# A change to a kernel

A Trainium2 kernel in raw Bass. Each change is traced through the code before it is run; then its result is given, and at the end why.

## The inputs

From the reference program:

~~~python
D_MODEL = 1024
BATCH = 1
SEQ = 128
DEPTH = 1
DEC_BATCH = 1
DEC_SEQ = 512
PAST_LEN = 128
GRID_W = 64
NA_HEADS = 8
NA_HEAD_DIM = 64
NA_WIDTH = NA_HEADS * NA_HEAD_DIM
NA_KH = 8
NA_KW = 16
NA_QB = 16
NA_KB = NA_QB + NA_KW
NA_SCALE = NA_HEAD_DIM ** -0.5
Q_BLOCK = 128
M_HEADS = 4
M_DK = 128
M_DV = 128
M_WIDTH = M_HEADS * M_DV
M_CHUNK = 128
M_SCALE = M_DK ** -0.5
M_F_BIAS_LO = 3.0
M_F_BIAS_HI = 6.0
CONV_WIDTH = 512
CONV_K = 3
D_FF = ((8 * D_MODEL // 3 + 255) // 256) * 256
N_BRANCH = 3
N_MOD = 6
EPS = 1e-6
NEG = -1e30
SPLITS = ([NA_WIDTH] * 3
          + [M_HEADS * M_DK, M_HEADS * M_DK, M_WIDTH, M_WIDTH, 2 * M_HEADS, 2 * M_HEADS]
          + [CONV_WIDTH] * 3
          + [N_BRANCH * D_MODEL])
D_IN = sum(SPLITS)
SPLIT_IDX = np.cumsum(SPLITS)[:-1].tolist()
kernel_name = 'hybrid_na_mlstm_conv_diffusion_step'
~~~

The reference program's inputs, by name, type and shape:

~~~text
x_prompt: float32 [1, 128, 1024]
x_sample: float32 [1, 512, 1024]
c: float32 [1, 1024]
cache_k: float32 [1, 1, 8, 128, 64]
cache_v: float32 [1, 1, 8, 128, 64]
state_C: float32 [1, 1, 2, 4, 128, 128]
state_n: float32 [1, 1, 2, 4, 128]
state_m: float32 [1, 1, 2, 4]
c_ctx: float32 [1024]
w_ada: float32 [1, 1024, 6144]
b_ada: float32 [1, 6144]
g_pre_mix: float32 [1, 1024]
g_post_mix: float32 [1, 1024]
g_pre_ffn: float32 [1, 1024]
g_post_ffn: float32 [1, 1024]
w_in: float32 [1, 1024, 8208]
b_gate: float32 [1, 3072]
m_b_i: float32 [1, 2, 4]
m_b_f: float32 [1, 2, 4]
na_rpb: float32 [1, 8, 15, 31]
m_norm_g: float32 [1, 512]
conv_w: float32 [1, 3, 512]
w_br_na: float32 [1, 512, 1024]
w_br_m: float32 [1, 512, 1024]
w_br_cv: float32 [1, 512, 1024]
w_out: float32 [1, 1024, 1024]
w_ffn_gate: float32 [1, 1024, 2816]
w_ffn_up: float32 [1, 1024, 2816]
w_ffn_down: float32 [1, 2816, 1024]
~~~

## The kernel

This version passes the check below. Parts that the changes do not touch are left out, as marked.

~~~python
import concourse.bass as bass
from concourse import mybir
from contextlib import ExitStack
F32 = mybir.dt.float32
F32R = mybir.dt.float32r
ALU = mybir.AluOpType
ACT = mybir.ActivationFunctionType
X = mybir.AxisListType.X
P = 128
D = 1024
KD = D // P
CTX, LAT = 128, 512
T = LAT + CTX
HT = T // 2
TT = T // P
EPS = 1e-6
HEADS, DH = 8, 64
GRID, ROWS = 64, LAT // 64
QB, KB, KW = 16, 32, 16
NQB = GRID // QB
KSTART = [min(max(j * QB - KW // 2, 0), GRID - KB) for j in range(NQB)]
# ... lines 22 to 25 left out
CH = LAT // P
RW = 36
FF = 2816
FK = FF // P
UW = 256
BIG = 1e30
ROOM = 212832
NA_SCALE = DH ** -0.5
# ... lines 34 to 43 stand in the diff
    for i in range(4):
        u += [ada(1, i), ada(0, i)]
    u.append(("v", 0, KD, 512))
    for p in range(2):
        u += [("q", p, KD, UW), ("k", p, KD, UW)]
    for kind in ("mq", "mk"):
        for p in range(2):
            u.append((kind, p, KD, UW))
    u.append(("mv", 0, KD, 512))
# ... lines 53 to 71 stand in the diff
        u += [("fg", i, KD, UW), ("fu", i, KD, UW)]
    for c in range(2):
        for i in range(6):
            u.append(("down", (c, i), DOWN_TILES[i], 512))
    return u
UNITS = weight_units()
BLOCKS_HELD = 4
FIRST_ADA = 8
def parts_of(n):
    kind, _, kc, w = UNITS[n]
    if n < FIRST_ADA:
        return 0
    return 1 if kind == "mif" else kc * w // 1024
BLOCKS = [(n, p) for n in range(len(UNITS)) for p in range(parts_of(n))]
BLOCK_OF = {np_: b for b, np_ in enumerate(BLOCKS)}
def block_shape(b):
    kind, _, kc, w = UNITS[BLOCKS[b][0]]
    if kind == "br":
        return 4, UW
    if kind in ("v", "mv", "out", "down"):
        return 2, 512
    return KD, P
UNIT_OF = {(k, w): n for n, (k, w, _, _) in enumerate(UNITS)}
NA_UNITS = ([("lat", hp, j) for hp in (0, 1) for j in range(NQB)] + [("ctx", 0, 0)]
            + [("lat", hp, j) for hp in (2, 3) for j in range(NQB)] + [("ctx", 1, 0)])
ML_UNITS = []
# ... lines 98 to 100 left out
for st in range(CH):
    for dr in range(2):
        for hp in range(2):
            ML_UNITS.append((st if dr == 0 else CH - 1 - st, dr, hp, st == 0, st == CH - 1))
# ... lines 105 to 111 stand in the diff
    def group(kind, unit, *what, bank=None):
        g = len(groups)
        groups.append(dict(kind=kind, unit=unit, what=what, eng=drain_engine(kind, what),
                           bank=g % 4 if bank is None else bank))
        plan.append(("group", g))
        return g
    def tiles(n):
        kind = UNITS[n][0]
# ... lines 120 to 123 left out
    def use(n, *parts):
        split_to(BLOCK_OF[n, parts[0]] + BLOCKS_HELD)
        for p in parts:
            plan.append(("use", BLOCK_OF[n, p]))
    def split_to(end):
        while ahead[0] < min(end, len(BLOCKS)):
# ... lines 130 to 147 stand in the diff
            if UNITS[n][:2] == ("cc", 0) and j == 0:
                plan.append(("mstat",))
            if UNITS[n][:2] == ("cx", 0) and j == 0:
# ... lines 151 to 164 left out
    for step, t in (("xsq", 0), ("xsq", 1), ("xsq", 2), ("xturn", 0), ("xsq", 3), ("xturn", 1), ("xsq", 4),
                    ("xturn", 2), ("xturn", 3), ("xturn", 4)):
# ... lines 167 to 190 left out
    while UNITS[n][0] != "out":
        kind, which = UNITS[n][0], UNITS[n][1]
        if kind != "ada":
# ... lines 194 to 199 left out
            if kind == "mv":
                for t in range(TT):
                    for j in range(4):
# ... lines 203 to 209 left out
                        else:
                            group("mv", n, t)
                        if t == TT - 1:
# ... lines 213 to 223 stand in the diff
                for s in range(N + 2):
                    side += [[("na", 0, s)], [("na", 1, s)]]
        if kind == "cx" and which == 0:
# ... lines 227 to 230 left out
            for c in range(TT):
                side.append([("hm", 0, c)])
        if kind == "mo" and which == 1:
# ... lines 234 to 239 stand in the diff
        for t in range(TT):
            if j == 3:
                group("out", UNIT_OF[("out", (0,))], 0, t, bank=t)
# ... lines 243 to 267 left out
        group(k, UNIT_OF[(k, i)], f, h, bank=(4 if k == "fu" else 0) + 2 * h + f)
# ... lines 269 to 283 left out
    for i in range(1, FK // 2):
        rounds.append(len(plan))
        for k in ("fg", "fu"):
            m = UNIT_OF[(k, i)]
            last = (k, i) == ("fu", FK // 2 - 1)
# ... lines 289 to 312 left out
PLAN, GROUPS, _rounds = make_plan()
# ... lines 314 to 319 left out
def drains(eng, g):
    return sum(1 for x in GROUPS[:g + 1] if x["eng"] == eng)
def last_user(bank, g):
    prev = [i for i in range(g) if GROUPS[i]["bank"] == bank]
# ... lines 324 to 336 stand in the diff
    kind, which = UNITS[n][:2]
    parts = [s for s in PLAN if s[0] == "part"]
    return "part", 1 + max(i for i, (_, k, c, t, j) in enumerate(parts)
# ... lines 340 to 345 stand in the diff
    k0, c0 = 0, 0
    if kind == "ada":
        return "w_ada", 0, which[0] * D + which[1] * P
    if kind in ("v", "mv"):
# ... lines 350 to 356 left out
    if kind in ("fg", "fu"):
# ... lines 358 to 360 left out
    if kind == "mif":
        return "w_in", 0, C_MIF
    return "w_in", 0, dict(q=C_NAQ, k=C_NAK, mq=C_MQ, mk=C_MK, mo=C_MO, cc=C_CC, cx=C_CX,
# ... lines 364 to 379 stand in the diff
        ctx.enter_context(nc.sbuf_tensor("whole", [P, ROOM // 4], F32))
        def at(name, shape, offset, dt=F32):
            size = 4
            for n in shape[1:]:
                size *= n
            assert offset + size <= ROOM, name
            return nc.alloc_sbuf_tensor_at(name, shape, dt, offset=base + offset)
        def chain(start, *items):
            got = []
            for name, shape, dt in items:
                got.append(at(name, shape, start, dt))
                size = 4
                for n in shape[1:]:
                    size *= n
                start += (size + 31) // 32 * 32
            return got, start
        (raw, w_hi, w_lo, h_hi, h_lo), R0 = chain(
# ... lines 397 to 406 stand in the diff
        mask_na = cst[:, 384:480].rearrange("p (y k) -> p y k", y=3)
        sel = cst[:, 480:736].rearrange("p (c m) -> p c m", c=2)
        (naq, nak, vtok, kct, bm, braw, sx, pt), _e = chain(
# ... lines 410 to 412 left out
        MQ = ROOM - 10240 * 3 - 10336
        assert _e <= MQ, _e
        (mq, mk, mv, att), _ = chain(
            MQ, ("mq", [P, MH, T], F32), ("mk", [P, MH, T], F32), ("mv", [P, TT, MH, 129], F32),
            ("att", [P, 4, T], F32))
# ... lines 418 to 421 left out
        ada0 = at("ada0", [P, FIRST_ADA, KD * UW], ROOM - FIRST_ADA * KD * UW * 4)
# ... lines 423 to 429 left out
        MG = _e - 5120 - 20480
        cu = at("cu", [P, 2, T], MG)
        t1 = at("t1", [P, 2, T], MG + 5120)
        ib = at("ib", [RW, T], R1 + 20480 * 2 + 2048)
        lf = at("lf", [RW, T], R1 + 20480 * 2 + 2048 + 2560)
        st = [at(f"stat{i}", [RW, T], R1 + 2560 * i) for i in range(7)]
# ... lines 436 to 444 stand in the diff
        h32 = at("h32", [P, 2, KD, P], _e)
        (ff, sg, y2, yb, yb_junk), _e = chain(
            R1 + 20480 + 8192, ("ff", [P, FK, T], F32), ("sg", [P, 4, HT], F32),
            ("y2", [P, TT, 512], F32), ("yb", [P, 2, 512], F32), ("yb_junk", [P, 512], F32))
        assert _e <= ROOM
        ps = ctx.enter_context(nc.psum_tensor("ps", [P, 8, 512], F32))
        A = [ps[:, 4 + i, :] for i in range(4)]
        def sem(name):
            return ctx.enter_context(nc.semaphore(name))
        def sems(names):
            return [sem(n) for n in names.split()]
        const_in, cols_in, kc_in, gb_in = sems("const_in cols_in kc_in gb_in")
        ada_in = [sem(f"ada_in{i}") for i in range(FIRST_ADA)]
        x_in = [sem(f"x_in{t}") for t in range(TT)]
# ... lines 459 to 465 stand in the diff
        act_order, dve_order, pool_order = sems("act_order dve_order pool_order")
        cond_zero, cond_rd = sems("cond_zero cond_rd")
        x_sq, x_rstd, x_nrm, x_tr = sems("x_sq x_rstd x_nrm x_tr")
        xt_dve, xt_act = sems("xt_dve xt_act")
        mod_in, h_aff, h_hid, h_lod = sems("mod_in h_aff h_hid h_lod")
        bias_rd, bias_zero, mv_ones = sems("bias_rd bias_zero mv_ones")
        na_sc, na_add, na_max, na_exp, na_prob, na_tr, na_pt, na_pv, na_out = sems(
            "na_sc na_add na_max na_exp na_prob na_tr na_pt na_pv na_out")
        f_neg, f_exp, f_ln, s_exp_in, s_exp, nat_rd, ms_tr, ms_rd, m_fin = sems(
            "f_neg f_exp f_ln s_exp_in s_exp nat_rd ms_tr ms_rd m_fin")
        ml_a, ml_dm, ml_e, ml_kw, ml_st, ml_b, ml_tmp, ml_c, ml_h = sems(
            "ml_a ml_dm ml_e ml_kw ml_st ml_b ml_tmp ml_c ml_h")
        conv_rd, bo_hid, bo_lod, merged_add = sems("conv_rd bo_hid bo_lod merged_add")
        mo_rd, hm_sq, hm_rstd, hm_nrm, hm_tr, hm_out = sems("mo_rd hm_sq hm_rstd hm_nrm hm_tr hm_out")
# ... lines 480 to 482 left out
        stored, c_out = sem("stored"), sems("c_out0 c_out1")
# ... lines 484 to 488 left out
        def wait_release(eng, b, rnd=0):
            kind, value = RELEASE[b]
            eng.wait_ge(dict(gemm=gemm_done, part=part_done, first=first_done)[kind], value + GROUPS_A_ROUND * rnd)
        def wait_lo(eng, b, rnd=0):
            eng.wait_ge(lo_done, hi_ready(b) + BLOCKS_HELD * rnd)
# ... lines 494 to 496 left out
        def weight(buf, n, k, f=0):
            kind = UNITS[n][0]
            if kind == "br":
                return block_of(buf, BLOCK_OF[n, 0])[:, k, f * P:(f + 1) * P]
            if kind in ("v", "mv", "out", "down"):
                per = block_shape(BLOCK_OF[n, 0])[0]
                return block_of(buf, BLOCK_OF[n, k // per])[:, k % per, :]
            return block_of(buf, BLOCK_OF[n, f])[:, k, :]
# ... lines 505 to 512 stand in the diff
        def _(sp):
# ... lines 514 to 520 stand in the diff
            def load_x(t):
                if t >= 2:
                    sp.wait_ge(x1_rd, t - 1)
                src = a["x_sample"][0, tok(t), :] if t < CH else a["x_prompt"][0]
                sp.dma_start(xb[:, t % 2, :], src).then_inc(xb_in[t % 2], 16)
            for t in range(TT):
                src = a["x_sample"][0, tok(t), :] if t < CH else a["x_prompt"][0]
                sp.dma_start(xt[:, t, :], src).then_inc(x_in[t], 16)
                if t == 0:
                    sp.dma_start(cst[:, :], a["consts"]).then_inc(const_in, 16)
            for i in range(4):
                for j in (2 * i, 2 * i + 1):
                    sp.dma_start(ada0[:, j, :], a["w_first"][j]).then_inc(ada_in[j], 16)
                load(i)
            sp.dma_start(kct[:, :, :], a["cache_k"]).then_inc(kc_in, 16)
            for step in PROGRAM:
# ... lines 537 to 544 left out
                elif step[0] == "na_end":
                    g = gid("kout", 0)
                    sp.wait_ge(dve_drain, drains("V", g))
# ... lines 548 to 552 left out
                elif step[0] == "kc":
                    sp.wait_ge(gemm_done, gid("ada_row", (0, 3)) + 1)
                    load_bias(sp, br0_in, 0)
                elif step[0] == "ml" and step[1] == 1 and ML_UNITS[step[2]][0] == CH:
                    n = step[2]
                    _, dr, hp, _, _ = ML_UNITS[n]
                    sp.wait_ge(ml_c, n + 1)
                    sp.dma_start(out["C"][0, 0, dr, 2 * hp:2 * hp + 2].rearrange("h d e -> d h e"),
# ... lines 561 to 566 stand in the diff
                    load_x(1)
                elif step[0] == "resid" and step[1] + 2 < TT:
                    load_x(step[1] + 2)
                elif step[0] == "final":
                    t = step[1]
                    sp.wait_ge(fin_rd, t + 1)
                    dst = out["ys"][0, tok(t), :] if t < CH else out["yp"][0]
                    sp.dma_start(dst, x1[:, t, :]).then_inc(stored, 16)
            sp.wait_ge(m_fin, 1)
            sp.dma_start(out["m"][0, 0, 0, :].rearrange("(h o) -> h o", o=1), small[0:4, 40:41]).then_inc(stored, 16)
            sp.dma_start(out["m"][0, 0, 1, :].rearrange("(h o) -> h o", o=1), small[32:36, 40:41]).then_inc(stored, 16)
            for s in c_out:
                sp.wait_ge(s, 64)
            sp.wait_ge(stored, 16 * (2 + TT + 2))
        @block.gpsimd
        def _(pool):
            seen = [0]
            def link(ins):
                seen[0] += 1
                ins.then_inc(pool_order, 1)
                pool.wait_ge(pool_order, seen[0])
# ... lines 588 to 613 left out
            for step in PROGRAM:
# ... lines 615 to 623 left out
                elif step[0] == "vout":
                    for t in range(CH):
                        pool.wait_ge(act_drain, drains("A", gid("v", 0, t)))
                        pool.dma_start(vline[tok(t), :], vst[:, t, :]).then_inc(v_out, 16)
                    pool.wait_ge(v_out, 16 * CH)
                    for j in range(NQB):
                        for c in range(2):
                            src = bass.AP(vline.tensor, (4 * c * GRID + KSTART[j]) * 512,
                                          [[GRID * 512, 4], [512, KB], [1, 512]])
                            pool.dma_start(vtok[:, 2 * j + c, :], src).then_inc(v_in, 16)
# ... lines 634 to 637 left out
                        pool.wait_ge(bias_rd, 3 * (hp + 1))
                        load_bias(pool, br_in, hp + 1)
                elif step[0] == "mstat":
# ... lines 641 to 654 stand in the diff
                    pool.wait_ge(act_drain, drains("A", step[1]))
                    v = mo[:, 2 * UNITS[x["unit"]][1] + f, half(h)]
                    nc.gpsimd.tensor_scalar(v, v, 0.5, 0.5, ALU.mult, ALU.add).then_inc(mo_rd, 1)
# ... lines 658 to 673 left out
                elif step[0] == "final":
# ... lines 675 to 678 left out
                    rstd(v, v, 1, D).then_inc(z_rstd, 1)
        @block.scalar
        def _(act):
            seen = [0]
            def link(ins):
                seen[0] += 1
                ins.then_inc(act_order, 1)
                act.wait_ge(act_order, seen[0])
# ... lines 687 to 694 stand in the diff
                act.wait_ge(gemm_done, last_group + 1)
                act.wait_ge(*ready)
                for k in range(4):
                    nc.scalar.activation(bo_hi[:, k, :], src[:, k, :], ACT.Copy).then_inc(bo_hid, 1)
            def first_ff_hi(t):
                act.wait_ge(gemm_done, gid("fu", FK // 2 - 1, 1, 0 if t in FIRST_DOWN[0] else 1) + 1)
                act.wait_ge(dve_drain, drains("V", gid("fu", 0, 1, 1)))
                n = DOWN_TILES[0]
                nc.scalar.activation(h_hi[:, 0:n, tok(t)], ff[:, 0:n, tok(t)], ACT.Copy).then_inc(ffs_hi, 1)
            def ff_hi(o):
                kc, k0 = DOWN_TILES[o % 6], DOWN_FIRST[o % 6]
                if o < 2:
                    act.wait_ge(gemm_done, gid("fu", FK // 2 - 1, 1, 1) + 1)
# ... lines 708 to 714 left out
            def drain(g, rnd=0):
# ... lines 716 to 720 left out
                bank = ps[:, x["bank"], 0:HT]
                if kind == "q":
# ... lines 723 to 727 left out
                    src = bank[:, 0:(r1 - r0) * GRID].rearrange("p (r j c) -> p j r c", j=NQB, c=QB)
# ... lines 729 to 759 left out
                elif kind == "gate":
# ... lines 761 to 767 left out
                    nc.scalar.activation(gt[:, f, half(h)], bank, ACT.Tanh, scale=0.5,
                                         bias=half_bg[:, t:t + 1]).then_inc(act_drain, 1)
                elif kind == "mo":
                    f, h = x["what"]
                    act.wait_ge(gemm_done, g + 1)
                    act.wait_ge(ml_h, len(ML_UNITS))
# ... lines 774 to 780 stand in the diff
                    act.wait_ge(gemm_done, g + 1 + GROUPS_A_ROUND * rnd)
                    if which:
                        act.wait_ge(dve_drain, drains("V", gid("fu", which - 1, f, h)) + DRAINS_A_ROUND * rnd)
                    nc.scalar.activation(sg[:, 2 * f + h, :], bank, ACT.Silu).then_inc(act_drain, 1)
                elif kind in ("out", "down"):
                    c, t = x["what"]
                    full = ps[:, x["bank"], :]
# ... lines 788 to 799 left out
            for step in PROGRAM:
# ... lines 801 to 810 left out
                elif step[0] == "xsq":
                    t = step[1]
                    act.wait_ge(x_in[t], 16)
                    nc.scalar.activation(junk[:, :], xt[:, t, :], ACT.Square,
                                         accum_out=small[:, t:t + 1]).then_inc(x_sq, 1)
# ... lines 816 to 820 left out
                                         ACT.Copy).then_inc(xt_act, 1)
                elif step[0] == "down_unit":
                    if step[1] < 11:
# ... lines 824 to 831 stand in the diff
                    drain(step[1])
                elif step[0] == "hsplit":
                    for k in (2 * step[1], 2 * step[1] + 1):
                        act.wait_ge(h_aff, k + 1)
                        nc.scalar.activation(h_hi[:, k, :], xnt[:, k, :], ACT.Copy).then_inc(h_hid, 1)
                elif step[0] == "na":
                    _, sub, s = step
                    if sub == 0 and s < len(NA_UNITS):
# ... lines 840 to 844 left out
                        for i in range(m):
                            v = sx[:, b, i, :] if lat else sx[:, b, i // 2, (i % 2) * CTX:(i % 2 + 1) * CTX]
                            ins = nc.scalar.activation(v, v, ACT.Exp, bias=small[:, 16 + i:17 + i],
                                                       accum_out=small[:, 20 + i:21 + i])
# ... lines 849 to 867 left out
                elif step[0] == "ml":
                    _, sub, n = step
                    ch, dr, hp, first, last = ML_UNITS[n]
# ... lines 871 to 889 left out
                elif step[0] == "out_split":
                    _, k0, k1 = step
# ... lines 892 to 897 left out
                elif step[0] == "square2":
                    t = step[1]
                    act.wait_ge(x1_rd, t + 1)
                    nc.scalar.activation(junk2[:, :], x1[:, t, :], ACT.Square,
                                         accum_out=small[:, 8 + t:9 + t]).then_inc(x1_sq, 1)
# ... lines 903 to 917 left out
        def _(dve):
            seen = [0]
            def link(ins):
                seen[0] += 1
                ins.then_inc(dve_order, 1)
                dve.wait_ge(dve_order, seen[0])
            def split_low(b, rnd=0):
                dve.wait_ge(hi_done, hi_ready(b) + BLOCKS_HELD * rnd)
# ... lines 926 to 931 stand in the diff
                    nc.vector.tensor_tensor(bo_lo[:, k, :], src[:, k, :], bo_hi[:, k, :].bitcast(F32),
                                            ALU.subtract).then_inc(bo_lod, 1)
            def ff_lo(o):
                kc, k0 = DOWN_TILES[o % 6], DOWN_FIRST[o % 6]
# ... lines 936 to 940 left out
            def drain(g, rnd=0):
# ... lines 942 to 946 left out
                full = ps[:, x["bank"], :]
                bank = full[:, 0:HT]
                if kind in ("out", "down"):
                    c, t = x["what"]
                    cnd = 0 if t < CH else 1
# ... lines 952 to 957 stand in the diff
                dve.wait_ge(gemm_done, g + 1 + GROUPS_A_ROUND * rnd)
                if kind == "kout":
                    nc.vector.tensor_copy(sx[:, 0, :, :].rearrange("p a k -> p (a k)")[:, 0:512], full).then_inc(dve_drain, 1)
                elif kind == "mif":
# ... lines 962 to 964 left out
                    nc.vector.tensor_scalar(lf[:, half(h)], bank[64:64 + RW], gbias[:, 1:2], None,
                                            ALU.add).then_inc(dve_drain, 1)
                elif kind == "cx":
                    f, h = x["what"]
                    dve.wait_ge(act_drain, drains("A", gid("cc", which, f, h)))
# ... lines 970 to 981 left out
                elif kind == "br":
# ... lines 983 to 988 left out
                    dve.wait_ge(dve_drain, drains("V", g))
                    if b == 2:
                        nc.vector.tensor_copy(mg, v).then_inc(merged_add, 1)
                    else:
                        nc.vector.tensor_tensor(mg, mg, v, ALU.add).then_inc(merged_add, 1)
                elif kind == "ada_pair":
                    i = which[1]
                    v = mod[:, 0:2, 2 * i:2 * i + 2, :]
                    bc = cols[:, R_BADA:R_BADA + 16].rearrange("p (m k) -> p m k", m=2)[:, :, 2 * i:2 * i + 2]
                    nc.vector.tensor_tensor(v, full[:, 0:8].rearrange("p (m k c) -> p m k c", m=2, k=2),
                                            bc.unsqueeze(3).to_broadcast([P, 2, 2, 2]), ALU.add).then_inc(dve_drain, 1)
                    dve.wait_ge(dve_drain, drains("V", g))
                    v = mod[:, 0, 2 * i:2 * i + 2, :]
# ... lines 1002 to 1030 stand in the diff
                    tile = ff[:, 2 * which + f, half(h)] if isinstance(rnd, int) else \
                        ff[:, :, :].rearrange("p k t -> p (k t)")[:, bass.ds((2 * which + f) * T + h * HT
                                                                             + rnd * (2 * T), HT)]
                    nc.vector.tensor_tensor(tile, bank, sg[:, 2 * f + h, :], ALU.mult).then_inc(dve_drain, 1)
# ... lines 1035 to 1037 left out
            for step in PROGRAM:
                if step[0] == "ff_loop":
                    with dve.Fori(0, FF_ROUNDS) as rnd:
                        for s in FF_BODY:
                            if s[0] == "split":
                                split_low(s[1], rnd)
# ... lines 1044 to 1051 stand in the diff
                    nc.vector.tensor_scalar(xt[:, t, :], xt[:, t, :], small[:, 8 + t:9 + t], None,
                                            ALU.mult).then_inc(x_nrm, 1)
                elif step[0] == "xturn":
# ... lines 1055 to 1057 left out
                                          ).then_inc(xt_dve, 1)
                elif step[0] == "down_unit":
                    if step[1] < 11:
# ... lines 1061 to 1067 stand in the diff
                elif step[0] == "group":
                    drain(step[1])
                elif step[0] == "h":
# ... lines 1071 to 1075 left out
                    dve.wait_ge(mod_in, i + 1)
                    dve.wait_ge(dve_drain, drains("V", gid("ada_pair", (0, i))))
# ... lines 1078 to 1087 left out
                elif step[0] == "na":
                    _, sub, s = step
# ... lines 1090 to 1326 left out
                elif step[0] == "final":
# ... lines 1328 to 1332 left out
                    nc.vector.scalar_tensor_tensor(x1[:, t, 512:D], yb[:, t % 2, :], r, x1[:, t, 512:D],
                                                   ALU.mult, ALU.add).then_inc(fin_rd, 1)
                    dve.wait_ge(fin_rd, t + 1)
        @block.tensor
        def _(pe):
            def bank_free(g, rnd=0):
                prev = last_user(GROUPS[g]["bank"], g)
                if prev is not None:
                    e = GROUPS[prev]["eng"]
                    pe.wait_ge(act_drain if e == "A" else dve_drain, drains(e, prev) + DRAINS_A_ROUND * rnd)
            def three(dst, wh, wl, xh, xl, first, last):
                nc.tensor.matmul(dst, wh, xh, start=first, stop=False)
# ... lines 1345 to 1353 stand in the diff
                x = GROUPS[g]
                kind, n, what = x["kind"], x["unit"], x["what"]
                which = UNITS[n][1]
                full = ps[:, x["bank"], :]
# ... lines 1358 to 1370 stand in the diff
                    for m in range(2):
                        for k in range(2):
# ... lines 1373 to 1388 stand in the diff
                elif kind in ("out", "down"):
                    part(kind, what[0], what[1], 3 if kind == "out" else 5).then_inc(gemm_done, 1)
                    return
# ... lines 1392 to 1394 left out
                else:
                    f, h = what
                    halved = ("half", g) in PLAN
                    first, last = (0, 4) if half_only else (4, KD) if halved else (0, UNITS[n][2])
# ... lines 1399 to 1434 left out
            def part(kind, c, t, i):
# ... lines 1436 to 1460 left out
            for step in PROGRAM:
# ... lines 1462 to 1566 left out
                elif step[0] == "ml":
                    _, sub, n = step
                    ch, dr, hp, first, last = ML_UNITS[n]
# ... lines 1570 to 1621 left out
def constants():
# ... lines 1623 to 1628 left out
    for y, j in enumerate((0, 1, 3)):
        q = j * QB + QB - 1 - np.arange(P)[:, None] % QB
        k = KSTART[j] + np.arange(KB)[None, :]
        lo = np.clip(q - KW // 2, 0, GRID - KW)
        c[:, 384 + y * KB:384 + (y + 1) * KB] = np.where((k >= lo) & (k < lo + KW), 0, -BIG)
    for v in range(2):
# ... lines 1635 to 1641 stand in the diff
    import numpy as np
    import concourse.bacc as bacc
    from concourse.bass_utils import run_bass_kernel_spmd
    x = {n: np.ascontiguousarray(v) for n, v in inputs.items()}
    given = {n: x[n] for n in _PLAIN}
    given["consts"] = constants()
    blocks = np.zeros((len(STORED), P, 1024), np.float32)
    for b in range(len(BLOCKS)):
        name, k0, c0 = origin(b)
        kc, w = block_shape(b)
        dst = blocks[STORED_AT[name, k0, c0]].reshape(P, kc, w)
# ... lines 1653 to 1658 stand in the diff
    given["w_blocks"] = blocks
    given["w_first"] = np.stack([
        x["w_ada"][0, :, m * D + i * UW:m * D + (i + 1) * UW].reshape(KD, P, UW).transpose(1, 0, 2).reshape(P, KD * UW)
        for _, (m, i), _, _ in UNITS[:FIRST_ADA]])
# ... lines 1663 to 1669 stand in the diff
    span = first.reshape(P, 1) + np.arange(512)[None, :]
    given["rpb"] = np.ascontiguousarray(rpb[:, span].reshape(4, 2, P, 512).transpose(0, 2, 1, 3))
    given["cache_k"] = np.ascontiguousarray(
# ... lines 1673 to 1681 left out
        gb[32 * d:32 * d + MH, 1] = x["m_b_f"][0, d]
        gb[32 * d:32 * d + MH, 2] = x["state_m"][0, 0, d]
    given["gbias"] = gb
# ... lines 1685 to 1691 stand in the diff
~~~

## The check

Each version is built for the chip and then run in the instruction-level simulator with its race detector on. The run must end, and the outputs must be finite and agree with the reference within bounds. A version can fail by a data race, a semaphore race, a deadlock, NaN or inf, wrong values, a read of memory that it has not written, or a refusal by the build. The simulator fills memory that was never written with NaN and refuses most reads of bytes that still belong to an earlier tile.

## Change 1, to the kernel above

~~~diff
--- before.py
+++ after.py
@@ -34,10 +34,11 @@
 M_SCALE = DK ** -0.5
 C_NAQ, C_NAK, C_NAV, C_MQ, C_MK, C_MV, C_MO, C_MIF = 0, 512, 1024, 1536, 2048, 2560, 3072, 3584
 C_CB, C_CC, C_CX, C_GATE = 3600, 4112, 4624, 5136
-R_BADA, R_GPM, R_GPF, R_BG, R_MG, R_CW, R_C = 0, 48, 56, 64, 88, 92, 104
-NROWS = 120
+R_BADA, R_GPM, R_GPF, R_BG, R_MG, R_CW, R_C, R_GPO = 0, 48, 56, 64, 88, 92, 104, 120
+NROWS = 136
 DOWN_TILES = [2] + [4] * ((FK - 2) // 4)
 DOWN_FIRST = [sum(DOWN_TILES[:i]) for i in range(len(DOWN_TILES))]
+ADA_PER_GATE = {2: (0, 0, 0, 0), 0: (4, 4, 4, 4), 1: (6, 5, 4, 1)}
 def weight_units():
     u = []
     ada = lambda which, i: ("ada", (which, i), KD, UW)
@@ -53,19 +54,15 @@
     u.append(("mif", 0, KD, P))
     for p in range(2):
         u += [("cc", p, KD, UW), ("cx", p, KD, UW), ("cb", p, KD, UW)]
-    late = {2: (4, 3), 0: (2,), 1: (5,)}
-    spread = {2: (2, 2, 2, 2), 0: (2, 2, 2, 2), 1: (3, 3, 2, 0)}
+    late = [("ada", (m, j), KD, P) for m in (2, 4, 3, 5) for j in range(KD)]
     for b in (2, 0, 1):
         if b == 0:
             u += [("mo", 0, KD, UW), ("mo", 1, KD, UW)]
         for i in range(4):
             u.append(("gate", (b, i), KD, UW))
-            j0 = sum(spread[b][:i])
-            extra = [[("ada", (m, j), KD, P) for j in range(j0, j0 + spread[b][i])] for m in late[b]]
-            if b == 2:
-                u += extra[0]
+            for _ in range(ADA_PER_GATE[b][i]):
+                u.append(late.pop(0))
             u.append(("br", (b, i), 4, UW))
-            u += extra[-1]
     for c in range(2):
         u.append(("out", (c,), KD, 512))
     for i in range(FK // 2):
@@ -105,7 +102,7 @@
 def is_ada(b):
     return UNITS[BLOCKS[b][0]][0] == "ada"
 def drain_engine(kind, what):
-    return "V" if kind in ("cx", "cb", "br", "mif", "ada_col", "ada_pair", "fu", "kout", "out", "down") else "A"
+    return "V" if kind in ("cx", "cb", "br", "mif", "ada_pair", "fu", "kout", "out", "down") else "A"
 FIRST_DOWN = ([0, 1], [2, 3, 4])
 def make_plan():
     plan, groups = [], []
@@ -130,18 +127,23 @@
             b = ahead[0]
             ahead[0] += 1
             plan.append(("split", b))
-            if is_ada(b):
-                while len(pending) >= 2:
-                    group("ada_col", pending.pop(0))
-                plan.append(("use", b))
-                group("ada_row", BLOCKS[b][0])
-                pending.append(BLOCKS[b][0])
-    pending = []
+            if is_ada(b) and UNITS[BLOCKS[b][0]][1][1] == KD - 1:
+                plan.append(("ada_fin", UNITS[BLOCKS[b][0]][1][0]))
     held = []
     side = []
     def unit(n):
+        kind, which = UNITS[n][:2]
         for j, emit in enumerate(tiles(n)):
-            if j % 2 == 0 and j // 2 < parts_of(n):
+            if kind == "gate" and which[0] != 2:
+                g0 = BLOCK_OF[n, 0]
+                br = g0 + 2 + ADA_PER_GATE[which[0]][which[1]]
+                split_to([(g0 + 3 + br) // 2, (g0 + 2 + 3 * br) // 4, br + 1, br + 2][j])
+                if j % 2 == 0:
+                    plan.append(("use", g0 + j // 2))
+            elif kind == "br" and which[0] != 2 and j == 0:
+                split_to(BLOCK_OF[n, 0] + 3)
+                plan.append(("use", BLOCK_OF[n, 0]))
+            elif j % 2 == 0 and j // 2 < parts_of(n):
                 use(n, j // 2)
             if UNITS[n][:2] == ("br", (1, 3)) and j % 2:
                 plan.append(("out_split", j // 2, j // 2 + 1))
@@ -213,11 +215,10 @@
                             split_to(BLOCK_OF[n, j] + BLOCKS_HELD + 1)
             else:
                 unit(n)
-            last = UNITS[n][:2] == ("br", (1, 3))
-            if last:
+            if UNITS[n][:2] == ("br", (1, 3)):
                 plan.append(("out_split", 2, 4))
-            while pending:
-                group("ada_col", pending.pop(0), bank=5 + len(pending) if last else None)
+            if UNITS[n][:2] == ("br", (0, 2)):
+                plan.append(("ada_rows", 2))
         if kind == "k":
             if which == 0:
                 N = len(NA_UNITS)
@@ -234,6 +235,7 @@
             for c in range(TT + 2):
                 side.append([("hm", 1, c)] * (c < TT) + [("hm", 2, c - 2)] * (c >= 2))
         n += 1
+    plan.append(("ada_rows", 5))
     plan.append(("out_start",))
     for j in range(4):
         use(UNIT_OF[("out", (0,))], j)
@@ -324,13 +326,15 @@
     return prev[-1] if prev else None
 def release_of(b):
     n, p = BLOCKS[b]
-    by_column = block_shape(b) == (KD, P) and UNITS[n][0] != "ada"
+    if is_ada(b):
+        return None
+    by_column = block_shape(b) == (KD, P)
     if n == FIRST_ADA and p < 3:
         return "first", p + 1
     if UNITS[n][0] in ("mv", "out") and p < 3:
         return "part", 1 + [s for s in PLAN if s[0] == "part"].index(
             ("part", UNITS[n][0], 0 if UNITS[n][0] == "mv" else UNITS[n][1][0], TT - 1, p))
-    mine = [g for g, x in enumerate(GROUPS) if x["unit"] == n and x["kind"] not in ("ada_col", "ada_pair", "kout")
+    mine = [g for g, x in enumerate(GROUPS) if x["unit"] == n and x["kind"] not in ("ada_pair", "kout")
             and (not by_column or x["what"][0] == p)]
     if mine:
         return "gemm", max(mine) + 1
@@ -340,6 +344,13 @@
                            if k == kind and (c, j) == which)
 def hi_ready(b):
     return sum(1 for i in range(b + 1) if not is_ada(i))
+def adas_done(b):
+    return sum(1 for i in range(b + 1) if is_ada(i))
+def holder(b):
+    b -= BLOCKS_HELD
+    while b >= 0 and is_ada(b):
+        b -= BLOCKS_HELD
+    return b
 def origin(b):
     n, part = BLOCKS[b]
     kind, which = UNITS[n][:2]
@@ -364,16 +375,15 @@
                            cb=C_CB)[kind] + which * UW + part * P
 STORED = list(dict.fromkeys(origin(b) for b in range(len(BLOCKS))))
 STORED_AT = {o: i for i, o in enumerate(STORED)}
-ADA = [n for n, u in enumerate(UNITS) if u[0] == "ada"]
 def ada_slot(n):
-    return ADA.index(n) % 2
+    return n % 2
 RELEASE = [release_of(b) for b in range(len(BLOCKS))]
 LAST = {}
 for _g, _x in enumerate(GROUPS):
     LAST[(_x["kind"], UNITS[_x["unit"]][1] if _x["kind"] not in ("kout",) else 0, _x["what"])] = _g
 def gid(kind, which, *what):
     return LAST[(kind, which, what)]
-def program(nc, a, out, vline):
+def program(nc, a, out, vline, gline):
     ctx = ExitStack()
     with ctx:
         base = (nc.sbuf_base + 31) // 32 * 32
@@ -397,10 +407,10 @@
             0, ("raw", [P, BLOCKS_HELD, 1024], F32), ("w_hi", [P, BLOCKS_HELD, 1024], F32R),
             ("w_lo", [P, BLOCKS_HELD, 1024], F32R),
             ("h_hi", [P, KD, T], F32R), ("h_lo", [P, KD, T], F32R))
-        (cst, cols, mod, half_bg, cond, small, adarow, gbias, neghalf), R1 = chain(
+        (cst, cols, mod, half_bg, cond, small, gcol, adarow, gbias, neghalf), R1 = chain(
             R0, ("cst", [P, 736], F32), ("cols", [P, NROWS], F32), ("mod", [P, 4, KD, 2], F32),
             ("half_bg", [P, 24], F32), ("cond", [P, KD, 32], F32),
-            ("small", [P, 64], F32), ("adarow", [P, 2, UW], F32), ("gbias", [RW, 3], F32),
+            ("small", [P, 64], F32), ("gcol", [P, 2, 2, KD], F32), ("adarow", [P, 2, UW], F32), ("gbias", [RW, 3], F32),
             ("neghalf", [P, 8], F32))
         ident = cst[:, 0:128]
         mask_m = cst[:, 128:384].rearrange("p (d t) -> p d t", d=2)
@@ -436,9 +446,10 @@
         mo = at("mo", [P, MH, T], MQ)
         hmt = at("hmt", [P, MH, T], MQ + 10240)
         g1 = at("g1", [P, 2, D], MQ + 20480)
-        bb1 = at("bb1", [P, 2, D], MQ + 20480 + 10336)
+        condr = at("condr", [P, 2, D], MQ + 20480 + 10336)
+        prod = [at("prod0", [P, D], MG - 2 * 1056 - 2048),
+                at("prod1", [P, D], MG - 2 * 1056 - 3 * 2048 - 128 - 640 - 2560)]
         g2 = at("g2", [P, 2, D], R1 + 20480)
-        bb2 = at("bb2", [P, 2, D], R1 + 20480 + 8192)
         x1 = at("x1", [P, TT, D], R1)
         (xb, xn, junk2), _e = chain(
             R1 + 20480 + 8192 + 27648, ("xb", [P, 2, D], F32), ("xn", [P, 2, D], F32), ("junk2", [P, D], F32))
@@ -459,7 +470,8 @@
         raw_in = [sem(f"raw_in{i}") for i in range(BLOCKS_HELD)]
         vc_in, br0_in, br_in, state_in = sems("vc_in br0_in br_in state_in")
         v_out, v_in = sems("v_out v_in")
-        bc1_in, bc2_in = sems("bc1_in bc2_in")
+        condr_in, condr_rd, ada_done, gcol_rd, gl_out, g1_in, g2_in = sems(
+            "condr_in condr_rd ada_done gcol_rd gl_out g1_in g2_in")
         xb_in = sems("xb_in0 xb_in1")
         hi_done, lo_done = sems("hi_done lo_done")
         gemm_done, part_done, first_done, act_drain, dve_drain = sems("gemm_done part_done first_done act_drain dve_drain")
@@ -505,8 +517,6 @@
         def source(b, rnd=0):
             i = STORED_AT[origin(b)]
             return a["w_blocks"][bass.ds(i + rnd * BLOCKS_HELD, 1), :, :].rearrange("b p w -> p (b w)")
-        def row_to_all(name, c0):
-            return bass.AP(a[name].tensor, c0, [[0, P], [1, D]])
         def load_bias(eng, landed, hp):
             eng.dma_start(braw[:, :, :], a["rpb"][hp]).then_inc(landed, 16)
         @block.sync
@@ -514,7 +524,7 @@
             sp.dma_start(cols[:, :], a["cols"]).then_inc(cols_in, 16)
             def load(b, rnd=0):
                 if b >= BLOCKS_HELD and is_ada(b - BLOCKS_HELD):
-                    wait_release(sp, b - BLOCKS_HELD)
+                    sp.wait_ge(ada_done, adas_done(b - BLOCKS_HELD))
                 elif b >= BLOCKS_HELD:
                     wait_lo(sp, b - BLOCKS_HELD, rnd)
                 sp.dma_start(raw[:, b % BLOCKS_HELD, :], source(b, rnd)).then_inc(raw_in[b % BLOCKS_HELD], 16)
@@ -561,6 +571,23 @@
                                  cout[:, n % 2, :, 0:128]).then_inc(c_out[n % 2], 16)
                     sp.dma_start(out["n"][0, 0, dr, 2 * hp:2 * hp + 2].rearrange("h d -> d h"),
                                  cout[:, n % 2, :, 128], allow_slow_non_contiguous=True).then_inc(c_out[n % 2], 16)
+                elif step[0] == "ada_fin" and step[1] in (2, 5):
+                    q = (2, 5).index(step[1])
+                    sp.wait_ge(gcol_rd, q + 1)
+                    sp.dma_start(bass.AP(gline.tensor, q * 2 * D, [[1, P], [P, 2 * KD]]),
+                                 gcol[:, q].rearrange("p c k -> p (c k)"),
+                                 allow_slow_non_contiguous=True).then_inc(gl_out, 16)
+                elif step[0] == "ada_rows":
+                    q = (2, 5).index(step[1])
+                    sp.wait_ge(gl_out, 16 * (q + 1))
+                    if q == 0:
+                        sp.wait_ge(ml_h, len(ML_UNITS))
+                    else:
+                        sp.wait_ge(hm_tr, TT)
+                        for s in c_out:
+                            sp.wait_ge(s, 64)
+                    src = bass.AP(gline.tensor, q * 2 * D, [[0, P], [D, 2], [1, D]])
+                    sp.dma_start((g1, g2)[q][:, :, :], src).then_inc((g1_in, g2_in)[q], 16)
                 elif step[0] == "xload":
                     sp.wait_ge(mg_lod, KD)
                     load_x(0)
@@ -641,14 +668,10 @@
                     pool.wait_ge(stored, 32)
                     pool.wait_ge(na_out, len(NA_UNITS))
                     pool.dma_start(cl[:, :, :], a["state"]).then_inc(state_in, 16)
-                elif step == ("use", BLOCK_OF[UNIT_OF[("gate", (0, 0))], 0]):
+                elif step == ("use", BLOCK_OF[UNIT_OF[("mo", 0)], 0]):
                     pool.wait_ge(bo_lod, 8)
-                    pool.dma_start(bb1[:, 0, :], row_to_all("b_ada", 2 * D)).then_inc(bc1_in, 16)
-                    pool.dma_start(bb1[:, 1, :], row_to_all("g_post_mix", 0)).then_inc(bc1_in, 16)
-                elif step == ("use", BLOCK_OF[UNIT_OF[("gate", (1, 0))], 0]):
-                    pool.wait_ge(hm_tr, TT)
-                    pool.dma_start(bb2[:, 0, :], row_to_all("b_ada", 5 * D)).then_inc(bc2_in, 16)
-                    pool.dma_start(bb2[:, 1, :], row_to_all("g_post_ffn", 0)).then_inc(bc2_in, 16)
+                    src = bass.AP(a["cond_rows"].tensor, 0, [[0, P], [D, 2], [1, D]])
+                    pool.dma_start(condr[:, :, :], src).then_inc(condr_in, 16)
                 elif step[0] == "group" and GROUPS[step[1]]["kind"] == "mo":
                     x = GROUPS[step[1]]
                     f, h = x["what"]
@@ -687,8 +710,8 @@
             def split_hi(b, rnd=0):
                 s = b % BLOCKS_HELD
                 act.wait_ge(raw_in[s], 16 * (b // BLOCKS_HELD + 1) + 16 * rnd)
-                if b >= BLOCKS_HELD:
-                    wait_release(act, b - BLOCKS_HELD, rnd)
+                if holder(b) >= 0:
+                    wait_release(act, holder(b), rnd)
                 ins = nc.scalar.activation(w_hi[:, s, :], raw[:, s, :], ACT.Copy)
                 ins.then_inc(hi_done, 1)
             def branch_hi(src, last_group, ready, k0):
@@ -774,7 +797,7 @@
                     nc.scalar.activation(mo[:, 2 * which + f, half(h)], bank, ACT.Tanh, scale=0.5).then_inc(act_drain, 1)
                 elif kind == "ada_row":
                     act.wait_ge(gemm_done, g + 1)
-                    nc.scalar.activation(adarow[:, ada_slot(n), 0:UNITS[n][3]], ps[:, x["bank"], 0:UNITS[n][3]],
+                    nc.scalar.activation(adarow[:, ada_slot(n), :], ps[:, x["bank"], 0:UW],
                                          ACT.Copy).then_inc(act_drain, 1)
                 elif kind == "fg":
                     f, h = x["what"]
@@ -824,8 +847,11 @@
                         ff_hi(step[1] + 1)
                 elif step[0] == "use":
                     n, part = BLOCKS[step[1]]
-                    if UNITS[n][:2] == ("gate", (0, 0)) and part == 0:
+                    if UNITS[n][:2] == ("mo", 0) and part == 0:
                         branch_hi(att, gid("br", (2, 3), 1, 1), (na_out, len(NA_UNITS)), 4)
+                    if UNITS[n][:2] == ("mo", 1) and part == 0:
+                        act.wait_ge(condr_in, 16)
+                        nc.scalar.activation(condr[:, :, :], condr[:, :, :], ACT.Silu).then_inc(condr_rd, 1)
                     if UNITS[n][:2] == ("gate", (1, 0)) and part == 0:
                         branch_hi(hmt, gid("br", (0, 3), 1, 1), (hm_out, TT), 8)
                 elif step[0] == "group":
@@ -926,6 +952,31 @@
                 s = b % BLOCKS_HELD
                 nc.vector.tensor_tensor(w_lo[:, s, :], raw[:, s, :], w_hi[:, s, :].bitcast(F32),
                                         ALU.subtract).then_inc(lo_done, 1)
+            def ada_block(b):
+                m, i = UNITS[BLOCKS[b][0]][1]
+                dve.wait_ge(raw_in[b % BLOCKS_HELD], 16 * (b // BLOCKS_HELD + 1))
+                if adas_done(b) == 1:
+                    dve.wait_ge(condr_rd, 1)
+                else:
+                    dve.wait_ge(ada_done, adas_done(b) - 1)
+                for c in range(2):
+                    to = gcol[:, (2, 5).index(m), c, i:i + 1] if m in (2, 5) else mod[:, 2 if m == 4 else 3, i, c:c + 1]
+                    ins = nc.vector.scalar_tensor_tensor(prod[c][:, :], raw[:, b % BLOCKS_HELD, :], 1.0, condr[:, c, :],
+                                                         ALU.mult, ALU.mult, accum_out=to)
+                ins.then_inc(ada_done, 1)
+            def ada_finish(m):
+                dve.wait_ge(ada_done, KD * (1 + (2, 4, 3, 5).index(m)))
+                v = gcol[:, (2, 5).index(m)].rearrange("p c k -> p k c") if m in (2, 5) else mod[:, 2 if m == 4 else 3]
+                r = R_BADA + 8 * m
+                link(nc.vector.tensor_tensor(v, v, cols[:, r:r + KD].unsqueeze(2).to_broadcast([P, KD, 2]), ALU.add))
+                if m in (2, 5):
+                    r = R_GPO + 8 * (2, 5).index(m)
+                    nc.vector.tensor_tensor(v, v, cols[:, r:r + KD].unsqueeze(2).to_broadcast([P, KD, 2]),
+                                            ALU.mult).then_inc(gcol_rd, 1)
+                elif m == 4:
+                    r = R_GPF
+                    link(nc.vector.scalar_tensor_tensor(v, v, 1.0, cols[:, r:r + KD].unsqueeze(2).to_broadcast([P, KD, 2]),
+                                                        ALU.add, ALU.mult))
             def branch_lo(src, k0):
                 for k in range(4):
                     dve.wait_ge(bo_hid, k0 + k + 1)
@@ -952,6 +1003,7 @@
                     cc = slice(c * 512, (c + 1) * 512)
                     sq, gd = ((y0_sq, y_sq), g1) if kind == "out" else ((z0_sq, z_sq), g2)
                     dst = x1[:, t, cc] if kind == "out" else yb[:, t % 2, :] if c else y2[:, t, :]
+                    dve.wait_ge(g1_in if kind == "out" else g2_in, 16)
                     dve.wait_ge(sq[c], t + 1)
                     nc.vector.tensor_tensor(dst, full, gd[:, cnd, cc], ALU.mult).then_inc(dve_drain, 1)
                     return
@@ -1002,29 +1054,6 @@
                     r = R_GPM + 2 * i
                     nc.vector.scalar_tensor_tensor(v, v, 1.0, cols[:, r:r + 2].unsqueeze(2).to_broadcast([P, 2, 2]),
                                                    ALU.add, ALU.mult).then_inc(mod_in, 1)
-                elif kind == "ada_col":
-                    m, i = which
-                    if m in (2, 5):
-                        gd, bb, landed = (g1, bb1, bc1_in) if m == 2 else (g2, bb2, bc2_in)
-                        dve.wait_ge(landed, 32)
-                        if m == 5:
-                            for s in c_out:
-                                dve.wait_ge(s, 64)
-                        cc = slice(i * P, (i + 1) * P)
-                        v = gd[:, :, cc]
-                        nc.vector.tensor_tensor(v, full[:, 0:2 * P].rearrange("p (c w) -> p c w", c=2),
-                                                bb[:, 0:1, cc].to_broadcast([P, 2, P]), ALU.add).then_inc(dve_drain, 1)
-                        dve.wait_ge(dve_drain, drains("V", g))
-                        link(nc.vector.tensor_tensor(v, v, bb[:, 1:2, cc].to_broadcast([P, 2, P]), ALU.mult))
-                    else:
-                        v = mod[:, 2 if m == 4 else 3, i, :]
-                        bc = cols[:, R_BADA + 8 * m + i:R_BADA + 8 * m + i + 1]
-                        nc.vector.tensor_tensor(v, full[:, 0:2], bc.to_broadcast([P, 2]), ALU.add).then_inc(dve_drain, 1)
-                        dve.wait_ge(dve_drain, drains("V", g))
-                        if m == 4:
-                            r = R_GPF + i
-                            nc.vector.scalar_tensor_tensor(v, v, 1.0, cols[:, r:r + 1].to_broadcast([P, 2]),
-                                                           ALU.add, ALU.mult).then_inc(mod_in, 1)
                 elif kind == "fu":
                     f, h = x["what"]
                     dve.wait_ge(act_drain, drains("A", gid("fg", which, f, h)) + DRAINS_A_ROUND * rnd)
@@ -1044,8 +1073,12 @@
                             elif s[0] == "group":
                                 drain(s[1], rnd)
                 elif step[0] == "split":
-                    if not is_ada(step[1]):
+                    if is_ada(step[1]):
+                        ada_block(step[1])
+                    else:
                         split_low(step[1])
+                elif step[0] == "ada_fin":
+                    ada_finish(step[1])
                 elif step[0] == "xsq":
                     t = step[1]
                     dve.wait_ge(x_rstd, t + 1)
@@ -1061,7 +1094,7 @@
                         ff_lo(step[1] + 1)
                 elif step[0] == "use":
                     n, part = BLOCKS[step[1]]
-                    if UNITS[n][:2] == ("gate", (0, 0)) and part == 0:
+                    if UNITS[n][:2] == ("mo", 0) and part == 0:
                         branch_lo(att, 4)
                     if UNITS[n][:2] == ("gate", (1, 0)) and part == 0:
                         branch_lo(hmt, 8)
@@ -1345,9 +1378,6 @@
                 nc.tensor.matmul(dst, wh, xl, start=False, stop=False)
                 return nc.tensor.matmul(dst, wl, xh, start=False, stop=last)
             def block_ready(b, rnd=0):
-                if is_ada(b):
-                    pe.wait_ge(raw_in[b % BLOCKS_HELD], 16 * (b // BLOCKS_HELD + 1))
-                    return
                 pe.wait_ge(hi_done, hi_ready(b) + BLOCKS_HELD * rnd)
                 wait_lo(pe, b, rnd)
             def group(g, rnd=0, half_only=False):
@@ -1358,13 +1388,12 @@
                 if kind not in ("out", "down", "mv") and (half_only or ("half", g) not in PLAN):
                     bank_free(g, rnd)
                 if kind == "ada_row":
-                    if n < FIRST_ADA:
-                        pe.wait_ge(ada_in[n], 16)
+                    pe.wait_ge(ada_in[n], 16)
                     for o in range(2):
                         for q in range(4):
                             k = 4 * o + q
-                            w = ada0[:, n, k * UW:(k + 1) * UW] if n < FIRST_ADA else weight(raw, n, k)
-                            ins = nc.tensor.matmul(full[32 * q:32 * q + 32, 0:UNITS[n][3]], cond[:, k, :], w,
+                            w = ada0[:, n, k * UW:(k + 1) * UW]
+                            ins = nc.tensor.matmul(full[32 * q:32 * q + 32, 0:UW], cond[:, k, :], w,
                                                    start=(o == 0), stop=(o == 1))
                 elif kind == "ada_pair":
                     pe.wait_ge(act_drain, drains("A", gid("ada_row", which)))
@@ -1373,16 +1402,6 @@
                             o = 4 * m + 2 * k
                             ins = nc.tensor.matmul(full[:, o:o + 2], adarow[:, m, k * P:(k + 1) * P], sel[:, :, 0],
                                                    start=True, stop=True)
-                elif kind == "ada_col":
-                    m = which[0]
-                    rowg = next(i for i in range(g - 1, -1, -1) if GROUPS[i]["kind"] == "ada_row" and GROUPS[i]["unit"] == n)
-                    pe.wait_ge(act_drain, drains("A", rowg))
-                    ar = adarow[:, ada_slot(n), :]
-                    if m in (2, 5):
-                        for c in range(2):
-                            ins = nc.tensor.matmul(full[:, c * P:(c + 1) * P], sel[:, c, :], ar[:, 0:P], start=True, stop=True)
-                    else:
-                        ins = nc.tensor.matmul(full[:, 0:2], ar[:, 0:P], sel[:, :, 0], start=True, stop=True)
                 elif kind == "kout":
                     for i in range(4):
                         ins = nc.tensor.transpose(full[:, i * P:(i + 1) * P], nak[:, i, LAT:T], ident)
@@ -1635,7 +1654,7 @@
         for q in range(4):
             c[32 * q + v, 480 + v * P:480 + (v + 1) * P] = 1
     return c
-_PLAIN = ["x_prompt", "x_sample", "b_ada", "g_post_mix", "g_post_ffn"]
+_PLAIN = ["x_prompt", "x_sample"]
 _OUTS = dict(yp=(1, CTX, D), ys=(1, LAT, D), k=(1, 1, HEADS, CTX, DH), v=(1, 1, HEADS, CTX, DH),
              C=(1, 1, 2, MH, DK, 128), n=(1, 1, 2, MH, DK), m=(1, 1, 2, MH))
 def kernel(**inputs):
@@ -1653,6 +1672,8 @@
         if c0 == C_MIF and name == "w_in":
             src = x[name][0, :, c0:c0 + 16].reshape(KD, P, 4, 4)
             dst.reshape(P, KD, 4, 32)[:, :, :, 0:4] = src.transpose(1, 0, 2, 3)
+        elif name == "w_ada":
+            blocks[STORED_AT[name, k0, c0]] = x[name][0, :, c0:c0 + P].T
         else:
             src = x[name][0, k0 * P:(k0 + kc) * P, c0:c0 + w].reshape(kc, P, w)
             dst[:] = src.transpose(1, 0, 2)
@@ -1663,7 +1684,8 @@
     b_ada = x["b_ada"].reshape(6, D)
     given["cols"] = np.ascontiguousarray(np.concatenate([b_ada[[1, 0, 2, 3, 4, 5]].reshape(-1, P)] + [
         x[n].reshape(-1, P) for n in (
-        "g_pre_mix", "g_pre_ffn", "b_gate", "m_norm_g", "conv_w", "c", "c_ctx")]).T)
+        "g_pre_mix", "g_pre_ffn", "b_gate", "m_norm_g", "conv_w", "c", "c_ctx", "g_post_mix", "g_post_ffn")]).T)
+    given["cond_rows"] = np.stack([x["c"][0], x["c_ctx"]])
     rpb = np.zeros((HEADS, 16 * 64), x["na_rpb"].dtype)
     rpb.reshape(HEADS, 16, 64)[:, 0:15, 16:47] = x["na_rpb"][0]
     first = (7 - np.arange(ROWS))[:, None] * 64 + np.arange(QB)[None, :]
@@ -1685,7 +1707,8 @@
     nc = bacc.Bacc("TRN2", target_bir_lowering=False, num_devices=1)
     a = {n: nc.dram_tensor("in_" + n, v.shape, F32, kind="ExternalInput").ap() for n, v in given.items()}
     vline = nc.dram_tensor("vline", (LAT, 512), F32).ap()
+    gline = nc.dram_tensor("gline", (2, 2, D), F32).ap()
     out = {n: nc.dram_tensor("out_" + n, shape, F32, kind="ExternalOutput").ap() for n, shape in _OUTS.items()}
-    program(nc, a, out, vline)
+    program(nc, a, out, vline, gline)
     r = run_bass_kernel_spmd(nc, [{"in_" + n: v for n, v in given.items()}], core_ids=[0])
     return tuple(r.results[0]["out_" + n] for n in _OUTS)
~~~

### Trace

1. Hunks in order.
- Constants: `NROWS` 120→136, `R_GPO`, `ADA_PER_GATE`.
- Units: 32 late ada blocks placed in branches 0 and 1; `ada_col` leaves the plan.
- `unit`: custom `split_to`/`use` for the gate and br units of branches 0 and 1; new steps `ada_fin`, `ada_rows`.
- `release_of`, `adas_done`, `holder`, `ada_slot`.
- SBUF: `gcol`, `condr`, `prod`; `bb1`, `bb2` gone. Semaphores `condr_in` to `g2_in`.
- SP: load wait, `gline` store, `g1`/`g2` loads. Pool: `condr` load. ACT: `holder`, Silu, `branch_hi` moved to `mo`. DVE: `ada_block`, `ada_finish`, wait for g1/g2. PE: late ada matmuls gone. Host: transposed `w_ada`, `cond_rows`, longer `cols`.

2. Counts. Branch 0 takes 4·4 = 16 blocks, branch 1 takes 6+5+4+1 = 16, and `late` holds 4·8 = 32. The m order 2, 4, 3, 5 matches the index in `ada_finish`, whose waits are 8, 16, 24, 32. Each `ada_fin` follows the split with index 7.

3. Values. The host stores `x[name][0, :, c0:c0+P].T`, so partition p holds column c0+p over 1024 rows. `condr[:, c, :]` holds 1024 conditioning values on every partition; product and sum give one column value. Rows of `cols`: 48+8+8+24+4+12 = 104, then c and c_ctx to 120, then two gains to 136. The b_ada permutation leaves m ≥ 2 in place. For m=4 the result is (v+b+1)·g, as before.

4. Does the DRAM turn keep its order? The write puts `gcol` (c,k) of partition p at p+128(8c+k), which is cD+128k+p. The read takes D values per c. SP waits `gcol_rd`, increments `gl_out` by 16, then waits 16 or 32 before reading. The first DMA is complete before the second read depends on it. Closed.

5. Is `condr` safe? `mv` takes 10320 bytes, padded to 10336, so `att` starts at MQ+30816, exactly where `condr` lies, with 8192 bytes, ending at MQ+39008 below ROOM. The pool waits `bo_lod` 8; the last four increments are from `branch_lo(att, 4)`, which waits for ACT's reads. ACT waits `condr_in` 16, applies Silu, increments `condr_rd`; the first ada block waits it. All ada reads follow.

6. Can that chain deadlock? Take gate (0,0) at g0; `mo` 1 is at g0-2, g0-1. Its first use splits below g0+2, so no ada block. Its second splits g0+2, the first ada, after ACT's Silu step. The `mo` 0 step precedes both. `mstat` already waited for all `na_out`. No cycle.

7. Raw slots. `load(b)` waits `ada_done` at the count for b-4 when that was ada, otherwise `lo_done`. The increment sits on the c=1 instruction, last of two on a strict FIFO engine. Later blocks wait `ada_done` of the preceding one, which also orders `prod` rewrites.

8. Does `w_hi` get overwritten early? `holder(b)` steps back by 4 past ada blocks, so it names the last true user of the slot. Four adas: br = g0+6; targets g0+4, g0+5, g0+7, g0+8. Split g0+6 → g0+2 ada → g0-2 and further back, released. Split g0+7 → g0-1, the previous br or, for gate (0,0), `mo` 1.

9. Gate (1,0), six adas: br = g0+8, targets g0+5, g0+6, g0+9, g0+10. At j=2, block g0+8 → g0+4 → g0, whose tiles 0 and 1 are done. At j=3, block g0+9 → g0+5 → g0+1, which tile 3, planned after this split, still reads. Is it a hang? ACT waits for the gemm of tile 3; PE needs only blocks already split and the bank of group g-4, whose drain stands earlier in the plan. The printed `unit` puts no other printed step between split and tile. PE proceeds, ACT resumes; a stall only.

10. Gate (1,3), one ada: br = g0+3, targets g0+3, g0+2, g0+4, g0+5. Block g0+4 at j=3 → g0, released after tile 1. Br then takes g0+5 → g0+1, all tiles emitted. Closed.

11. `g1` at MQ+20480 lies over `mv`; SP waits `ml_h` for all units. Readers wait `g1_in` 16. `g2` keeps the removed block's `c_out` waits and the old `hm_tr` wait. Both readers wait on the DMA.

12. `prod0` spans MG-4160 to MG-64, `prod1` MG-11584 to MG-7488. Which buffers lie there is in left-out lines. ML completion is covered: the `mo` 0 drains wait `ml_h` for all units and precede the Silu on ACT, hence `condr_rd`. Whether an hm buffer or `cout` shares these bytes is not shown.

13. Space: R1 grows 64 for `cols` and 128 for `gcol`. R1 = 90112+7360 = 97472. The ff chain adds 28672+56320+5120+10240+4096+2048 = 106496, ending at 203968, below 212832. The `_e <= MQ` total cannot be formed.

14. Removed `mod_in` increments for m=4: the printed wait is `mod_in, i + 1` for the first four. Later readers on DVE are ordered by `link`. A wait above 4 in left-out lines is not shown. For m=2 and 5, `gcol_rd` replaces the link, and only SP reads.

15. Operands: SBUF fp32 for in and out, a [P,1] accumulator output. The Trainium skill says an accumulator output is a second instruction on the Vector engine ("VectorE: DVE Perf Modes"); it does not say how this operation sums. Both inputs start at partition 0, so no hang from split quadrants.

16. Forecast: no printed line gives a fault. The riskiest new access is the write of `prod` over old ML bytes, closed for the ML part by `condr_rd` behind the `ml_h` wait. The remaining risk is its overlap with unseen buffers. A pass is expected.

Verdict before the run: it passes the check (chance of passing: 71 in 100).

### Result

The version passed the check.

## Why change 1 passed

A near version failed with a data race:

~~~text
RaceCondition: Single-core race (core 0)
WRITE(prod_111) without proper synchronization with prior op WRITE(prod_111) which is DVE instruction #561, but this WRITE is only synchronized with DVE instructions through #560.
[cut]
~~~

From that version to this one:

~~~diff
--- before.py
+++ after.py
@@ -448,5 +448,6 @@
         g1 = at("g1", [P, 2, D], MQ + 20480)
         condr = at("condr", [P, 2, D], MQ + 20480 + 10336)
-        prod = at("prod", [P, D], MG - 2 * 1056 - 2048)
+        prod = [at("prod0", [P, D], MG - 2 * 1056 - 2048),
+                at("prod1", [P, D], MG - 2 * 1056 - 3 * 2048 - 128 - 640 - 2560)]
         g2 = at("g2", [P, 2, D], R1 + 20480)
         x1 = at("x1", [P, TT, D], R1)
@@ -955,8 +956,11 @@
                 m, i = UNITS[BLOCKS[b][0]][1]
                 dve.wait_ge(raw_in[b % BLOCKS_HELD], 16 * (b // BLOCKS_HELD + 1))
-                dve.wait_ge(condr_rd, 1)
+                if adas_done(b) == 1:
+                    dve.wait_ge(condr_rd, 1)
+                else:
+                    dve.wait_ge(ada_done, adas_done(b) - 1)
                 for c in range(2):
                     to = gcol[:, (2, 5).index(m), c, i:i + 1] if m in (2, 5) else mod[:, 2 if m == 4 else 3, i, c:c + 1]
-                    ins = nc.vector.scalar_tensor_tensor(prod[:, :], raw[:, b % BLOCKS_HELD, :], 1.0, condr[:, c, :],
+                    ins = nc.vector.scalar_tensor_tensor(prod[c][:, :], raw[:, b % BLOCKS_HELD, :], 1.0, condr[:, c, :],
                                                          ALU.mult, ALU.mult, accum_out=to)
                 ins.then_inc(ada_done, 1)
~~~

The riskiest place is the unused product that each `scalar_tensor_tensor` in `ada_block` writes to memory. The near version wrote both conditioning products of a block to one `prod`, with no wait between c=0 and c=1. Before the pair, each block waited only on `raw_in` and on `condr_rd` 1, and neither names the preceding block's product writes.

Its message names two DVE writes of `prod_111`, the earlier being #561, with synchronization known only through #560. The likely pair is c=0 and c=1 of one block. Two ada blocks split back to back, with no `ada_finish` between them, were equally unordered on the printed lines.

Here `prod[c]` gives the two writes separate ranges, MG-4160 to MG-64 and MG-11584 to MG-7488. The next block rewrites them only after `dve.wait_ge(ada_done, adas_done(b) - 1)`. That increment sits on the preceding block's c=1 instruction. The message's "through #560" shows that the checker counts a synchronized DVE instruction as covering all earlier ones, so c=0 is covered too.

The deciding rule comes from the message: two DVE instructions that write the same bytes need a wait or an explicit drain between them. The VectorE page warns only of a same-engine read after write. Whether the chip would misorder the near version's writes is not run.

The trace in hindsight. The forecast was right. Step 7 decided it: waiting for the preceding block's `ada_done` "also orders `prod` rewrites". It did not say that `prod[c]` is what separates c=0 from c=1 inside a block, the likely pair of the near failure, though step 12 listed the two disjoint ranges.

Step 12 rested on left-out lines for what lay under `prod0` and `prod1`; the pass settles that overlap for the simulator. It also settles the unformed `_e <= MQ` total of step 13 and the unseen `mod_in` waits of step 14. Step 9's stall without a cycle is borne out by the run ending.

To carry over. When a change adds back-to-back DVE instructions whose main output is thrown away, check that output as a write: each rewrite of the same bytes needs its own buffer, or a wait or an explicit drain, within a loop body and between trips.
